# A change to a kernel

A Trainium2 kernel in raw Bass. Each change is traced through the code before it is run; then its result is given, and at the end why.

## The inputs

From the reference program:

~~~python
D_MODEL = 1024
BATCH = 1
SEQ = 1024
DEPTH = 1
DEC_BATCH = 8
DEC_SEQ = 1
PAST_LEN = 8192
PAGE_SIZE = 128
EPS = 1e-6
POOL_GROUPS = 4
POOL_IN = D_MODEL // 2
POOL_GC = POOL_IN // POOL_GROUPS
POOL_OUT_GC = D_MODEL // POOL_GROUPS
POOL_WINDOWS = (2, 4, 8, 16)
POOL_HIST = max(POOL_WINDOWS) - 1
RET_HEADS = 4
RET_DK = D_MODEL // 8
RET_DV = D_MODEL // RET_HEADS
RET_CHUNK = 128
ROPE_BASE = 10000.0
N_GROUPS = 4
EXPERTS_PER_GROUP = 8
N_EXPERTS = N_GROUPS * EXPERTS_PER_GROUP
TOP_K_EXPERT = 2
D_EXPERT = D_MODEL // 4
MOE_BLOCK = 128
QK_W = RET_HEADS * RET_DK
V_W = RET_HEADS * RET_DV
IN_SPLITS = (POOL_IN, POOL_IN + QK_W, POOL_IN + 2 * QK_W, POOL_IN + 2 * QK_W + V_W, POOL_IN + 2 * QK_W + V_W + D_MODEL)
IN_WIDTH = POOL_IN + 2 * QK_W + V_W + 2 * D_MODEL
kernel_name = 'hybrid_pool_retention_hmoe_step'
_drawn_inputs = setup_inputs
def setup_inputs(seed: int = 0) -> dict:
    key = jax.random.key(seed)
    ks = jax.random.split(key, 18)
    def nrm(k, shape, scale):
        return jax.random.normal(k, shape, jnp.float32) * scale
    return {
        'x_prompt': nrm(ks[0], (BATCH, SEQ, D_MODEL), 1.0),
        'x_sample': nrm(ks[1], (DEC_BATCH, DEC_SEQ, D_MODEL), 1.0),
        'state_pool': nrm(ks[2], (DEPTH, DEC_BATCH, POOL_HIST, POOL_IN), 1.0),
        'state_ret': nrm(ks[3], (DEPTH, DEC_BATCH, RET_HEADS, RET_DK, RET_DV), 0.5),
        'g_mix': 1.0 + nrm(ks[4], (DEPTH, D_MODEL), 0.05),
        'w_in': nrm(ks[5], (DEPTH, D_MODEL, IN_WIDTH), D_MODEL ** -0.5),
        'w_pool': nrm(ks[6], (DEPTH, POOL_GROUPS, POOL_GC, POOL_OUT_GC), POOL_GC ** -0.5),
        'pool_scale': 1.0 + nrm(ks[7], (DEPTH, D_MODEL), 0.1),
        'ret_gn': 1.0 + nrm(ks[8], (DEPTH, D_MODEL), 0.05),
        'w_out': nrm(ks[9], (DEPTH, D_MODEL, D_MODEL), D_MODEL ** -0.5),
        'g_ffn': 1.0 + nrm(ks[10], (DEPTH, D_MODEL), 0.05),
        'w_grp': nrm(ks[11], (DEPTH, D_MODEL, N_GROUPS), D_MODEL ** -0.5),
        'w_exp': nrm(ks[12], (DEPTH, D_MODEL, N_GROUPS, EXPERTS_PER_GROUP), D_MODEL ** -0.5),
        'w1': nrm(ks[13], (DEPTH, N_EXPERTS, D_MODEL, D_EXPERT), D_MODEL ** -0.5),
        'w3': nrm(ks[14], (DEPTH, N_EXPERTS, D_MODEL, D_EXPERT), D_MODEL ** -0.5),
        'w2': nrm(ks[15], (DEPTH, N_EXPERTS, D_EXPERT, D_MODEL), D_EXPERT ** -0.5),
        'g_final': 1.0 + nrm(ks[16], (D_MODEL,), 0.05),
    }
def setup_inputs(seed=0):
    import zlib
    import numpy as np
    out = dict(_drawn_inputs(seed))
    spreads = {}
    factors = {}
    for name, (base, spread) in spreads.items():
        noise = np.random.default_rng([zlib.crc32(name.encode()), seed]).standard_normal(out[name].shape)
        drawn = base * np.exp(spread * noise) if base else spread * noise
        out[name] = __import__('jax').numpy.asarray(drawn.astype(out[name].dtype))
    for name, factor in factors.items():
        out[name] = (out[name] * factor).astype(out[name].dtype)
    return out
~~~

## The kernel

This version passes the check below. Parts that the changes do not touch are left out, as marked.

~~~python
from contextlib import ExitStack
import numpy as np
import concourse.bass as bass
from concourse import mybir
F32 = mybir.dt.float32
F32R = mybir.dt.float32r
BF16 = mybir.dt.bfloat16
I32 = mybir.dt.int32
U32 = mybir.dt.uint32
ALU = mybir.AluOpType
ACT = mybir.ActivationFunctionType
AX = mybir.AxisListType.X
P = 128
D = 1024
KT = D // P
SEQ, NB, NTOK = 1024, 8, 1032
# ... lines 17 to 19 left out
H = 4
DV = 256
# ... lines 22 to 27 left out
SPILL = 16
# ... lines 29 to 84 left out
QMASK = TILE + 2 * NT
KMASK = QMASK + NB * 32
IOTA = KMASK + NB
MISC = IOTA + SPILL + 4
class Region:
    def __init__(self, nc, start, size):
        self.nc, self.at, self.end, self.where = nc, start, start + size, {}
    def place(self, name, shape, dtype):
        t = self.nc.alloc_sbuf_tensor_at(name, list(shape), dtype, offset=self.at)
        self.where[name] = self.at
# ... lines 95 to 113 left out
def newton_rsqrt(steps, eng, half, y, t, rounds=3):
    for r in range(rounds):
        steps.do(eng.tensor_scalar(t, y, y, half, ALU.mult, ALU.mult))
        last = eng.tensor_scalar(y, t, 1.5, y, ALU.add, ALU.mult)
# ... lines 118 to 129 left out
def step_kernel(nc, x_prompt, x_sample, state_pool, state_ret, g_mix, w_in, w_pool, pool_scale, ret_gn,
                w_out, g_ffn, w_grp, w_exp, w1, w3, w2, g_final, c_cs, c_hc, c_misc,
                y_prompt, y_sample, pool_p, ret_p, pool_s, ret_s):
# ... lines 133 to 139 left out
    with ExitStack() as ctx:
        def sem(name):
            return ctx.enter_context(nc.semaphore(name))
        banks = [ctx.enter_context(nc.psum_tensor(f"bank{i}", [P, 512], F32)) for i in range(8)]
# ... lines 144 to 147 left out
        misc = whole.place("misc", [P, MISC], F32)
# ... lines 149 to 156 left out
        wvg_raw = nc.alloc_sbuf_tensor_at("wvg_raw", [P, 3, KT, DV], F32, offset=at_vg)
# ... lines 158 to 165 left out
        rb = Region(nc, at_small, whole.end - at_small)
# ... lines 167 to 170 left out
        state_hi, state_lo = (rb.place(f"state_{n}", [P, DV], F32R) for n in ("hi", "lo"))
        rb.at = at_hc + H * HCW * 4
        queries_f = [nc.alloc_sbuf_tensor_at(f"queries{i}", [P, P], F32, offset=rb.where[f"qx_lo{i}"]) for i in range(2)]
        gn_b = rb.place("gn_b", [P, DV], F32)
        v_lo = rb.place("v_lo", [P, DV], F32R)
        kz_lo = [rb.place(f"kz_lo{i}", [P, P], F32R) for i in range(2)]
        scm_lo = [rb.place(f"scm_lo{i}", [P, P], F32R) for i in range(2)]
        scores_f = [nc.alloc_sbuf_tensor_at(f"scores{i}", [P, P], F32, offset=rb.where[f"scm_lo{i}"]) for i in range(2)]
        line = [rb.place(f"line{i}", [P, SPAN + 1], F32) for i in range(3)]
        qT = rb.place("qT", [P, NTOK], F32)
        kT = rb.place("kT", [P, NTOK], F32)
# ... lines 182 to 187 stand in the diff
        ps_b = rb.place("ps_b", [P, DV], F32)
        vb = [rb.place(f"v{i}", [P, DV], F32R) for i in range(2)]
# ... lines 190 to 197 left out
        qm = rb.place("qm", [P, NB, 32], F32)
        ps32 = rb.place("ps32", [P, 32], F32)
        line_hi, line_lo = (nc.alloc_sbuf_tensor_at(f"line_{n}", [P, SPAN + 1], F32R, offset=rb.where[at])
                            for n, at in (("hi", "line0"), ("lo", "line1")))
        wp_hi, wp_lo = (nc.alloc_sbuf_tensor_at(f"wp_{n}", [P, DV], F32R, offset=rb.where[at])
                        for n, at in (("hi", "wp"), ("lo", "ps_b")))
        hist = nc.alloc_sbuf_tensor_at("hist", [P, P], F32, offset=rb.where["scm1"])
        kblk = nc.alloc_sbuf_tensor_at("kblk", [P, NB, P], F32R, offset=rb.where["line2"])
        kw = nc.alloc_sbuf_tensor_at("kw", [P, P], F32, offset=rb.where["line2"])
        ks = nc.alloc_sbuf_tensor_at("ks", [P, P], F32R, offset=rb.where["kz0"])
        vs = nc.alloc_sbuf_tensor_at("vs", [P, DV], F32R, offset=rb.where["v0"])
        rot = nc.alloc_sbuf_tensor_at("rot", [P, TC], F32, offset=rb.where["line2"])
# ... lines 210 to 212 left out
        mT = [[rh.place(f"mT_{n}{i}", [P, KT, P], F32R) for n in ("hi", "lo")] for i in range(2)]
        mi = [nc.alloc_sbuf_tensor_at("mixed_in0", [P, D], F32, offset=at_raw),
              rh.place("mixed_in1", [P, D], F32)]
        rw = Region(nc, at_W, 2 * 3 * KT * (P + DV) * 4)
        wo = [[rw.place(f"wo_{n}{k}", [P, D], F32R) for n in ("hi", "lo")] for k in range(KT)]
        rc = Region(nc, at_small, whole.end - at_small)
        xr = [rc.place(f"x_again{i}", [P, D], F32) for i in range(2)]
        wo_raw = [nc.alloc_sbuf_tensor_at(f"wo_raw{k}", [P, D], F32, offset=at) for k, at in zip(range(3, KT), [
            rb.where["line0"], rc.where["x_again1"]] + [rw.where[f"wo_lo{k}"] for k in range(5, KT)])]
# ... lines 222 to 226 left out
        slot_hot = nc.alloc_sbuf_tensor_at("slot_hot", [P, NT, 2, P], BF16, offset=rc.at)
# ... lines 228 to 232 left out
        planes = nc.alloc_sbuf_tensor_at("planes", [P, NT, 2, 2, NE], BF16, offset=rc.at)
        rc.at += NT * 2 * 2 * NE * 2
        rc.at = max(rc.at, at_small + 4 * (3 * D + 2 * D + 4 * D + 4 * FE + 5 * FE))
# ... lines 236 to 328 left out
        def head_col(j):
            return small[:, NOW + j:NOW + j + 1]
# ... lines 331 to 336 left out
        ss_in = [sem(f"sample_state_in{i}") for i in range(2)]
        ss_out = [sem(f"sample_state_out{i}") for i in range(2)]
# ... lines 339 to 370 left out
        by_sp = {n: sem(n) for n in ("head_stored",)}
        S = {**by_pe, **by_act, **by_dve, **by_pool, **by_sp}
# ... lines 373 to 378 left out
        def after(n):
            return max(n, 0) + 1 if isinstance(n, int) else n + 1
        def carried(eng, who):
            eng.sem_inc(carrier[who], 1)
# ... lines 383 to 391 left out
        def load_piece(eng, q, h, n):
            eng.wait_ge(S["w_lo"], after(n - 2))
# ... lines 394 to 413 left out
        WOUT0 = 18 * H
        def load_wout(eng, q):
            eng.wait_ge(S["w_lo"], after(WOUT0 + q - 2))
# ... lines 417 to 421 left out
        def round_wout_rest(act, ks):
            for k in ks:
                act.wait_ge(wo_in[k - 3], 32 if k < 6 else 16)
                act.activation(wo[k][0][:, :], wo_raw[k - 3][:, :], ACT.Copy).then_inc(S["w_hi"], 1)
        def low_wout_rest(dve, i):
            for k in (3 + i,) if i < 3 else (6, 7):
                dve.wait_ge(S["w_hi"], after(WOUT0 + 6 + k - 2))
                dve.tensor_tensor(wo[k][1][:, :], wo_raw[k - 3][:, :], wo[k][0][:, :], ALU.subtract)\
                    .then_inc(S["w_lo"], 1)
# ... lines 431 to 435 left out
        def low_wout(dve, q):
            dve.tensor_tensor(wout_half(q, 1), raw[q % 3][:, :], wout_half(q, 0), ALU.subtract)\
                .then_inc(S["w_lo"], 1)
# ... lines 439 to 502 left out
        GAINS = 16 * (1 + NB)
# ... lines 504 to 508 left out
        def rows_of(n):
            return slice(0, SR if n == SAMPLES else P)
# ... lines 511 to 516 left out
        def load_mixed(sp, t):
            s = t % 2
            if t >= 2:
                sp.wait_ge(S["ct_mm"], after(2 * (t - 1)))
            sp.wait_ge(mix_out[s], 16 * ((5 - s) * (H - 1) + 1) + 16 * (t // 2))
            if t == CH:
                sp.dma_start(mi[s][0:NB, :], mixed_d[SEQ:NTOK, :]).then_inc(mi_in[s], 16)
            else:
                sp.dma_start(mi[s][:, :], mixed_d[t * P:(t + 1) * P, :]).then_inc(mi_in[s], 16)
        def load_x(sp, t):
            s = t % 2
            if t == 1:
                sp.wait_ge(S["w_lo"], after(WOUT0 + 8))
            if t >= 2:
                sp.wait_ge(S["x2_done"], after(2 * (t - 1)))
            if t == CH:
                sp.dma_start(xr[s][0:NB, :], x_s).then_inc(xr_in[s], 16)
            else:
                sp.dma_start(xr[s][:, :], x_p[t * P:(t + 1) * P, :]).then_inc(xr_in[s], 16)
        def first_loads_c(sp, i):
            if i == 0:
                sp.wait_ge(S["qk_ev"], after(6 * H))
                sp.wait_ge(S["pool_ready"], after(H))
                load_wout_rest(sp, range(3, 5))
                sp.wait_ge(S["w_lo"], after(WOUT0 + 6))
# ... lines 542 to 550 stand in the diff
            elif i == 3:
                router_loads(sp)
        def router_loads(sp):
            sp.wait_ge(S["skv_mm"], after(4 * H))
            sp.dma_start(gffn_b[:, :], g_ffn[0:1, :].to_broadcast([P, D])).then_inc(route_in, 16)
# ... lines 556 to 559 left out
        def stage_c_sp(sp):
            for t in range(2, CH + 1):
                if t < CH:
                    load_mixed(sp, t + 1)
                load_x(sp, t)
            def weights(b, s, g):
                if is_first(b, 2):
                    sp.wait_ge(S["wo_used"], after(b + 1))
                elif is_first(b, 3):
                    sp.wait_ge(S["w_mm"], after(NT))
                    sp.wait_ge(xg_in[0], 16)
                elif is_first(b, 4):
                    sp.wait_ge(S["h2_done"], after(NT))
                    sp.wait_ge(x2_out, 16 * (NT + 1))
                else:
                    sp.wait_ge(S["up_used"], after(KT * (b - SLOTS + 1)))
                    if not isinstance(b, int):
                        carried(sp, "sp")
# ... lines 578 to 580 left out
                if not is_first(b, SLOTS + 1):
                    sp.wait_ge(S["down_used"], after(4 * (b - SLOTS)))
                    if not isinstance(b, int):
                        carried(sp, "sp")
                down_weights(sp, expert_of((s - 1) % ROUND, g - (s == 0)), (s - 1) % SLOTS)
            sp.dma_start(gfin_b[:, :], g_final.unsqueeze(0).to_broadcast([P, D])).then_inc(gains_in, 16)
# ... lines 587 to 589 left out
            def more(b, i):
                sp.wait_ge(S["down_used"], after(4 * b))
                carried(sp, "sp")
# ... lines 593 to 631 left out
        def stage_c_act(act):
# ... lines 633 to 747 left out
            for n, (kind, i) in enumerate(ORDER):
                if kind == "tile":
                    act.wait_ge(rows_in[i], 32)
                elif kind == "block":
# ... lines 752 to 755 left out
                act.activation(junk_f[rows_of(n), 0:tile_of(n).shape[1]], tile_of(n), ACT.Square, scale=D ** -0.5,
# ... lines 757 to 765 left out
        def three(pe, out, lhs, rhs, first, last):
            pe.matmul(out, lhs[0], rhs[0], start=first, stop=False)
            pe.matmul(out, lhs[0], rhs[1], start=False, stop=False)
            return pe.matmul(out, lhs[1], rhs[0], start=False, stop=last)
        def mixed_over(pe, t):
            s = t % 2
            for b in range(2):
# ... lines 773 to 777 left out
                else:
                    pe.wait_ge(S["m_lo"], after(2 * (t - 1) + b + 1))
                for j in range(4):
                    mm = pe.transpose(turned_mixed(t, b)[:, j * P:(j + 1) * P],
                                      mi[s][:, (4 * b + j) * P:(4 * b + j + 1) * P], ident)
                mm.then_inc(S["ct_mm"], 1)
        def stage_c_pe(pe, last_samples):
# ... lines 785 to 800 stand in the diff
                if ks[0] == 0:
                    pe.wait_ge(S["m_lo"], after(2 * CH + 2))
                    pe.wait_ge(S["x2_done"], after(2 * (CH - 1)))
                for k in ks:
                    for wi in range(2):
                        for n in halves:
                            mm = pe.matmul(banks[4 + n][:, :], mT[0][0][:, k, :], wo[k][wi][:, n * 512:(n + 1) * 512],
                                           start=(k == 0 and wi == 0), stop=(k == KT - 1 and wi == 1))
                return mm
            def x2_over(t, b):
# ... lines 811 to 813 left out
                if t == CH and b == 1:
                    pe.wait_ge(S["m_lo"], after(2 * CH + 1))
                    out = banks[0]
                m = columns(t)
                for j in range(4):
                    k = 4 * b + j
                    mm = pe.transpose(out[:, j * m:(j + 1) * m], x2[0:m, t, k * P:(k + 1) * P], ident[0:m, 0:m])
                mm.then_inc(S["t2_mm"], 1)
            def router(t):
# ... lines 823 to 828 left out
                for k in range(KT):
                    mm = pe.matmul(banks[7][0:columns(t), at:at + 36], h2T[t % 2][:, k, 0:columns(t)], wr[:, k, :],
                                   start=(k == 0), stop=(k == KT - 1))
                mm.then_inc(S["l_mm"], 1)
            def count(t):
# ... lines 834 to 836 left out
                mm = pe.matmul(banks[7][:, at:at + NE], count_b[:, 0, :], both_b[:, t, :], start=True, stop=(t == 0))
                if t > 0:
                    pe.wait_ge(S["before_done"], after(t))
                    mm = pe.matmul(banks[7][:, at:at + NE], count_b[:, 1, :], before_b[:, t, :], start=False, stop=True)
                mm.then_inc(S["count_mm"], 1)
            def listing(t):
                pe.wait_ge(S["hot_done"], after(t + 1))
                for j in range(2):
                    for a in range(2):
                        mm = pe.matmul(banks[2][:, 0:NE], slot_hot[:, t, j, :], planes[:, t, a, j, :],
                                       start=(t + j + a == 0), stop=(t == CH and j + a == 2))
                if t == CH:
                    mm.then_inc(S["list_mm"], 1)
# ... lines 850 to 905 left out
            def spill_list():
                pe.wait_ge(S["spill_hot"], after(1))
                for i in range(2 * NT):
                    mm = pe.matmul(banks[0][:, 0:6 * SPILL], ov_hot[:, i, :], ov_planes[:, i, :], start=(i == 0),
                                   stop=(i == 2 * NT - 1))
                mm.then_inc(S["spill_mm"], 1)
            def x_over(b, slot, used):
                pe.wait_ge(xg_in[slot], 16 * used)
                view = xg[slot][:, :].rearrange("p (d k) -> p k d", k=KT)
                for n in range(2):
                    pe.wait_ge(S["xT_lo_ev"], after(2 * (b - 1) + n + 1))
                    for j in range(4):
                        mm = pe.transpose(banks[n][:, j * P:(j + 1) * P], view[:, 4 * n + j, :], ident)
                    mm.then_inc(S["xt2_mm"], 1)
            def up(b, slot, s2, ks=range(KT)):
                pe.wait_ge(S["a_done"], after(b - 1))
                out = banks[2 + s2][:, :].rearrange("p (j f) -> p j f", j=2)
                for k in ks:
# ... lines 924 to 927 left out
                    mm = three(pe, out, [t[:, k, :] for t in xT[s2]], [w13_hi[:, k, :, :], w13_lo[slot][:, :, k, :]],
                               k == 0, k == KT - 1)
                    mm.then_inc(S["up_used"], 1)
            def a_over(b, s2):
# ... lines 932 to 934 left out
                for i in range(2):
                    mm = pe.transpose(banks[4][:, i * P:(i + 1) * P], view[:, i, :], ident)
                mm.then_inc(S["at_mm"], 1)
            def down(b, slot, s2, js=range(4)):
# ... lines 939 to 942 left out
                for j in js:
# ... lines 944 to 946 left out
                    mm = three(pe, down_bank(b, q), [t[:, i, :] for t in aT[s2]],
                               [high_of_down(b)[:, j, :], w2_lo[slot][:, i, q * 512:(q + 1) * 512]], i == 0, i == 1)
                    mm.then_inc(S["down_used"], 1)
            def weight_list():
                pe.wait_ge(S["hot_done"], after(NT + 1))
                for i in range(2 * NT):
                    mm = pe.matmul(banks[7][:, 0:3 * NE], slot_hot[:, i // 2, i % 2, :],
                                   w_planes[:, i, :, :].rearrange("p a e -> p (a e)"), start=(i == 0),
                                   stop=(i == 2 * NT - 1))
                mm.then_inc(S["list_mm"], 1)
# ... lines 957 to 986 left out
        def low_mixed(dve, t):
            s = t % 2
            for b in range(2):
                dve.wait_ge(S["m_hi"], after(2 * t + b + 1))
                at = (slice(None), slice(4 * b, 4 * b + 4), slice(None))
                dve.tensor_tensor(mT[s][1][at].rearrange("p k n -> p (k n)"), turned_mixed(t, b),
                                  mT[s][0][at].rearrange("p k n -> p (k n)"), ALU.subtract)\
                    .then_inc(S["m_lo"], 1)
        def low_samples(dve):
            for b in range(2):
# ... lines 997 to 999 left out
                dve.tensor_tensor(own[:, :, 32:32 + NB], turned_b[:, :, 0:NB], own[:, :, 0:NB], ALU.subtract)\
                    .then_inc(S["m_lo"], 1)
        def stage_c_dve(dve, front, finish_samples, finish_samples_rest):
# ... lines 1003 to 1102 left out
            for t in range(1, NT):
# ... lines 1104 to 1108 left out
                if t == 1:
# ... lines 1110 to 1112 left out
                    dve.wait_ge(S["head_stored"], after(H))
# ... lines 1114 to 1228 left out
            def same_rows():
                st.do(dve.tensor_reduce(row_of, misc[0:SR, IDENT:IDENT + SR].rearrange("p (r i) -> p r i", i=8),
                                        AX, ALU.add))
                dve.tensor_copy(same_row, row_of.unsqueeze(2).to_broadcast([SR, NB, 8])).then_inc(S["rows_known"], 1)
# ... lines 1233 to 1361 left out
        def stage_c_pool(pool):
# ... lines 1363 to 1366 left out
            for t in range(NT):
# ... lines 1368 to 1377 left out
                if t == CH:
                    pool.dma_start(h2_d[SEQ:NTOK, :], h2[s][0:NB, :]).then_inc(h2_out[s], 16)
                    pool.dma_start(sum_d[SEQ:NTOK, :], x2[0:NB, t, :]).then_inc(x2_out, 16)
# ... lines 1381 to 1468 left out
            def more(b, i):
# ... lines 1470 to 1476 left out
                carried(pool, "pool")
# ... lines 1478 to 1498 left out
        def _(sp):
# ... lines 1500 to 1513 left out
            sp.dma_start(xall[0:P - NB, CH, :], x_p[LAST:SEQ, :]).then_inc(rows_in[CH], 16)
            sp.dma_start(xall[P - NB:P, CH, :], x_s).then_inc(rows_in[CH], 16)
            sp.dma_start(cs[:, :, :], c_cs).then_inc(turns_in, 16)
            sp.dma_start(misc[:, P:MISC], c_misc[:, P:MISC]).then_inc(heads_in, 16)
# ... lines 1518 to 1522 left out
            def states(d, h, g):
                return d[0, 2 * g:2 * g + 2, bass.ds(h, 1)].rearrange("b a d v -> d (b a) v")
# ... lines 1525 to 1550 stand in the diff
                for s, v in ((ss_out[0], 32), (ss_out[1], 32), (st_out, 16), (u_out, 32)):
                    sp.wait_ge(s, v * h + v)
                    carried(sp, "sp")
                sp.sem_inc(S["head_stored"], 1)
            def pool_loads(h, first):
                if not first:
                    sp.wait_ge(S["o_mm"], after(8 * h))
                    carried(sp, "sp")
                    sp.wait_ge(S["wp_ready"], after(h))
                    carried(sp, "sp")
                    sp.wait_ge(S["so_mm"], after(4 * h - 3))
                    carried(sp, "sp")
                    sp.wait_ge(S["sgn_done"], after(9 * h))
                    carried(sp, "sp")
                sp.dma_start(hist[0:NB * HIST, :], state_pool[0].rearrange("b r c -> (b r) c")
# ... lines 1566 to 1569 left out
                for row, dst in ((pool_scale, ps_b), (ret_gn, gn_b)):
                    sp.dma_start(dst[:, :], row[0:1, bass.ds(h * DV, DV)].to_broadcast([P, DV])).then_inc(misc_in, 16)
            def head(h, first, last):
# ... lines 1573 to 1581 left out
                if not last:
# ... lines 1583 to 1587 left out
                if not first:
                    sp.wait_ge(S["so_mm"], after(4 * h))
                    carried(sp, "sp")
                for g in range(2):
                    load_states(h, g)
                sp.wait_ge(S["ut_ev"], after(h + 1))
                carried(sp, "sp")
# ... lines 1595 to 1604 left out
        def round_piece(act, q, h, n):
            if isinstance(h, int) and h == 0 and q >= 6:
                act.wait_ge(wvg_in[(q - 6) // 4], 16)
                if q == 14:
                    act.wait_ge(S["w_lo"], after(6))
# ... lines 1610 to 1623 left out
        def _(act):
# ... lines 1625 to 1654 left out
            def between_u(n):
# ... lines 1656 to 1664 left out
                elif n == 2:
# ... lines 1666 to 1673 left out
            def head(h, first, last):
                act.wait_ge(S["v_mm"], after(9 * h))
                for n in range(3):
# ... lines 1677 to 1692 left out
                    else:
                        act.activation(line[0][:, HIST + 2 * TC:HIST + SEQ], bank[:, 0:TC - NB], ACT.Copy)
                        act.activation(line[0][:, HIST + SEQ + HIST:SPAN:16], bank[:, TC - NB:TC], ACT.Copy)\
# ... lines 1696 to 1700 left out
                act.activation(tail[:, :, 0:HIST], banks[4][:, 0:NB * HIST].rearrange("p (b s) -> p b s", b=NB),
                               ACT.Copy).then_inc(S["hist_ev"], 1)
                act.wait_ge(S["ut_mm"], after(h + 1))
                act.wait_ge(S["head_stored"], after(h))
                act.activation(uout[:, :, :], banks[5][:, 0:2 * P].rearrange("p (a n) -> p a n", a=2), ACT.Copy)\
                    .then_inc(S["ut_ev"], 1)
                act.wait_ge(S["now_ready"], after(h + 1))
# ... lines 1708 to 1714 stand in the diff
                        act.activation(kz[c % 2][:, :], banks[4][:, 0:P], ACT.Identity, scale=head_col(0))\
                            .then_inc(S["kz_ev"], 1)
                    else:
                        act.activation(ks[:, :], banks[4][:, 0:P], ACT.Copy, scale=P ** -0.5).then_inc(S["kz_ev"], 1)
                    if 1 <= c <= 6:
                        if c == 1:
                            act.wait_ge(S["uqk_mm"], after(9 * h + 9))
                        if not last:
# ... lines 1723 to 1726 left out
                    if c < 2:
                        act.wait_ge(S["so_mm"], after(4 * h))
# ... lines 1729 to 1735 left out
                    else:
                        act.activation(vs[64:P, :], banks[2][64:P, 0:DV], ACT.Copy)
                        act.activation(vs[32:64, :], banks[2][64:Q3, 0:DV], ACT.Copy).then_inc(S["v_ev"], 1)
                        if last:
# ... lines 1740 to 1747 left out
        def sample_bank(h):
            return banks[7 if isinstance(h, int) and h == H - 1 else 6]
        @block.tensor
        def _(pe):
# ... lines 1752 to 1757 left out
            def h_over(g, ks):
                for t in range(3 * g, 3 * g + 3) if g < 2 else (CH, 6, 7):
                    if ks[0] == 0:
                        pe.wait_ge(S["normed"], after((t if g < 2 else CH) + 1))
                    at = (t % 3) * P if t < CH else 2 * P - (P - NB)
                    for k in ks:
                        pe.wait_ge(S["h_lo"], after(KT * g + k - 5))
                        mm = pe.transpose(turned(g, k)[:, at:at + P], xall[:, t, k * P:(k + 1) * P], ident)
                        if t % 3 == 2 if g < 2 else t == 7:
                            mm.then_inc(S["xt_mm"], 1)
                    if g == 0 and ks[0] == 0:
                        idle_first(3)
            def quarter(i):
                return slice(Q3, P) if i == 0 else slice(64, Q3)
# ... lines 1772 to 1777 stand in the diff
                    mm.then_inc(S["skv_mm"], 1)
                def read(g):
# ... lines 1780 to 1790 stand in the diff
                elif 3 <= n <= 6:
                    if n == 3:
# ... lines 1793 to 1796 left out
                        pooled = sample_bank(h)[Q3:P, DV:2 * DV]
                        if h == H - 1:
                            pe.matmul(pooled, ps32[:, :], wp[:, :], start=True, stop=True)
                        else:
# ... lines 1801 to 1808 stand in the diff
                        idle_first(6)
                        h_over(0, range(0, 6))
                        h_over(0, range(6, KT))
                    elif i in (2, 5):
                        h_over(1 if i == 2 else 2, range(0, 6))
                    elif i in (3, 6):
# ... lines 1815 to 1817 left out
                    elif i >= 2:
# ... lines 1819 to 1821 left out
                    for k in range(KT):
                        if tc == 0 and k % 4 == 0:
                            pe.wait_ge(S["w_lo"], after(2 * j + k // 4 + 1))
                        if j == 0:
                            pe.wait_ge(S["h_lo"], after(KT * tc + k + 1))
                        mm = three(pe, out, [w[:, j, k, :] for w in wuqk],
                                   [x[:, k, tc * TC:(tc + 1) * TC] for x in hT], k == 0, k == KT - 1)
                    mm.then_inc(S["uqk_mm"], 1)
                    if i == 6:
                        pe.wait_ge(misc_in, 80)
                        pe.transpose(banks[4][:, 0:NB * HIST], hist[0:NB * HIST, :],
                                     ident[0:NB * HIST, 0:NB * HIST]).then_inc(S["ht_mm"], 1)
            def head(h, first):
                if first:
                    first_products()
                for n in range(9 if not first else 0):
# ... lines 1838 to 1841 left out
                    elif n < 5:
# ... lines 1843 to 1845 left out
                    if tc == 0:
                        pe.wait_ge(S["w_lo"], after(18 * h + 2 * (j + 1)))
                    out = banks[n % 2][:, 0:TC]
                    for k in range(KT):
                        mm = three(pe, out, [w[:, j, k, :] for w in wuqk],
                                   [x[:, k, tc * TC:(tc + 1) * TC] for x in hT], k == 0, k == KT - 1)
                    mm.then_inc(S["uqk_mm"], 1)
                    if n == 7:
                        pe.wait_ge(misc_in, 80 * h + 80)
                        pe.wait_ge(S["kz_ev"], after(9 * h))
                        pe.transpose(banks[4][:, 0:NB * HIST], hist[0:NB * HIST, :],
                                     ident[0:NB * HIST, 0:NB * HIST]).then_inc(S["ht_mm"], 1)
# ... lines 1858 to 1875 left out
                def project(c, ks=range(KT)):
# ... lines 1877 to 1881 left out
                    else:
                        if c == 0:
                            pe.wait_ge(S["w_lo"], after(18 * h + 18))
# ... lines 1885 to 1887 left out
                    if c == CH:
                        gates = gates[:, :].rearrange("p (a n) -> p a n", a=2)
                        for k in range(KT):
                            x = hs[:, HSTEP * k:HSTEP * k + P]
                            for wi in range(2):
                                first, last = k == 0 and wi == 0, k == KT - 1 and wi == 1
# ... lines 1894 to 1900 left out
                    for k in ks:
                        x = [t[:, k, at:at + P] for t in hT]
                        for xi, wi in ((0, 0), (0, 1), (1, 0)):
                            first, last = k == 0 and xi + wi == 0, k == KT - 1 and xi == 1
# ... lines 1905 to 1952 left out
        def low_piece(dve, q, first=False):
            _, (hi, lo), (k, w) = piece(q, 0)
            src = first_raw(q) if first else raw[q % 3]
            dve.tensor_tensor(lo, src[:, :].rearrange("p (k n) -> p k n", k=k), hi, ALU.subtract)\
                .then_inc(S["w_lo"], 1)
        def low_in_place(dve, q):
            j, k = (q - 6) // 4, 2 * ((q - 6) % 4)
            dve.tensor_tensor(wvg[1][:, j, k:k + 2, :], wvg_raw[:, j, k:k + 2, :], wvg[0][:, j, k:k + 2, :],
                              ALU.subtract).then_inc(S["w_lo"], 1)
        @block.vector
        def _(dve):
# ... lines 1964 to 2008 left out
            def between_qk(n):
                if n == 1:
                    low_group(1, range(4, KT))
                elif n == 2:
# ... lines 2013 to 2016 left out
                elif n == 3:
# ... lines 2018 to 2020 left out
                elif n > 3:
                    for q in (range(6, 12), range(12, 14))[n - 4]:
                        low_first(q)
            def finish(h, c):
                r = slice(0 if c < CH else Q3, P)
# ... lines 2026 to 2028 left out
                else:
                    dve.wait_ge(S["so_mm"], after(4 * h + 4))
                dve.wait_ge(S["sig_done"], after(9 * h + c + 1))
                dve.wait_ge(S["sum_done"], after(9 * h + c))
                bank = banks[6] if c < CH else sample_bank(h)
                o = bank[r, 0:DV]
                if c == CH:
                    steps.do(dve.tensor_copy(onorm[r, :], bank[64:Q3, 0:DV]))
                    carried(dve, "dve")
                    steps.do(dve.tensor_tensor(onorm[r, :], o, onorm[r, :], ALU.add))
                    carried(dve, "dve")
# ... lines 2040 to 2043 left out
                carried(dve, "dve")
# ... lines 2045 to 2048 left out
            def finish_rest(h, c):
                r = slice(0 if c < CH else Q3, P)
# ... lines 2051 to 2058 left out
                dve.wait_ge(S["sgn_done"], after(9 * h + c + 1))
                dve.tensor_tensor(onorm[r, :], onorm[r, :], sgn[s][r], ALU.mult).then_inc(S["on_ready"], 1)
            def update(h, g):
# ... lines 2062 to 2068 stand in the diff
                if not first:
                    def lows(g):
                        for q in range(6 + 3 * g, 9 + 3 * g):
                            dve.wait_ge(S["w_hi"], after(18 * h + q + 1))
                            low_piece(dve, q)
                    lows(0)
# ... lines 2075 to 2081 stand in the diff
                    dve.wait_ge(misc_in, 80 * h + 80)
                    dve.tensor_copy(small[:, NOW:NOW + 8], head_tab(HC0, 8)).then_inc(S["now_ready"], 1)
                for n in range(3, 9):
# ... lines 2085 to 2092 left out
                    at = slice(tc * TC, (tc + 1) * TC)
                    dve.tensor_tensor(dst[:, at], bank[:, 0:TC], cs[:, 0, at], ALU.mult)
                    dve.tensor_tensor(rot[0:64, :], bank[64:P, 0:TC], cs[64:P, 1, at], ALU.mult)
                    steps.do(dve.tensor_tensor(rot[64:P, :], bank[0:64, 0:TC], cs[0:64, 1, at], ALU.mult))
# ... lines 2097 to 2104 stand in the diff
                        finish(h - 1, CH)
                    elif n == 7:
                        now_columns()
# ... lines 2108 to 2110 left out
                def low_k(c):
                    dve.wait_ge(S["kz_ev"], after(9 * h + c + 1))
                    dve.scalar_tensor_tensor(out=kz_lo[c % 2][:, :], in0=banks[4][:, 0:P], scalar=head_col(0),
                                             in1=kz[c % 2][:, :], op0=ALU.mult, op1=ALU.subtract)
                def low_v(c):
                    dve.wait_ge(S["v_ev"], after(9 * h + c + 1))
                    dve.tensor_tensor(v_lo[:, :], banks[2 + c % 2][:, 0:DV], vb[c % 2][:, :], ALU.subtract)
# ... lines 2118 to 2131 left out
                def pool_sums():
# ... lines 2133 to 2142 left out
                    steps.do(dve.scalar_tensor_tensor(
                        out=line[1][:, HIST:SPAN], in0=src[:, HIST:SPAN], scalar=head_col(3), in1=u[:, HIST:SPAN],
                        op0=ALU.mult, op1=ALU.subtract))
                    ins = dve.tensor_copy(ps32[:, 24:32], line[1][:, HIST + SEQ + HIST:SPAN:16])
                    if last:
                        ins.then_inc(S["pool_ready"], 1)
                def pooled_weights():
                    dve.wait_ge(misc_in, 80 * h + 80)
                    if last:
# ... lines 2152 to 2156 left out
                def pool_halves():
                    at = slice(HIST, HIST + SEQ)
# ... lines 2159 to 2162 left out
                def sample_queries():
                    dve.tensor_tensor(qm[:, :, :], qT[:, SEQ:NTOK].unsqueeze(2).to_broadcast([P, NB, 32]),
                                      misc[:, QMASK:QMASK + NB * 32].rearrange("p (b j) -> p b j", b=NB), ALU.mult)
                def grow_state(c):
                    dve.wait_ge(S["kv_mm"], after(8 * h + c + 1))
                    if c == 0:
                        dve.wait_ge(S["head_stored"], after(h))
                        ins = dve.tensor_copy(state[:, :], banks[7][:, 0:DV])
                    else:
                        dve.wait_ge(S["state_new"], after(8 * h + c))
                        ins = dve.scalar_tensor_tensor(out=state[:, :], in0=state[:, :], scalar=head_col(1),
                                                       in1=banks[7][:, 0:DV], op0=ALU.mult, op1=ALU.add)
                    ins.then_inc(S["state_new"], 1)
                def state_halves(c):
# ... lines 2177 to 2182 stand in the diff
                            pooled_weights()
                        pool_sums()
                        if not last:
                            pooled_weights()
# ... lines 2187 to 2192 stand in the diff
                    if 1 <= c <= 6:
                        dve.wait_ge(S["w_hi"], after(18 * (h + 1) + c))
                        if not last:
                            low_piece(dve, c - 1)
                        else:
                            low_wout(dve, c - 1)
                    if c == CH:
# ... lines 2200 to 2212 stand in the diff
                            .then_inc(S["gates_sum"], 1)
                    if c > 0:
                        grow_state(c - 1)
                        if c < CH:
                            low_v(c)
                        if c == CH and last:
# ... lines 2219 to 2229 stand in the diff
                    if c == 0:
                        low_v(0)
                        if not last:
                            pool_halves()
                        if not first:
                            finish_rest(h - 1, CH)
            head(0, True, False)
# ... lines 2237 to 2246 stand in the diff
            pool.dma_start(misc[:, 0:P], c_misc[:, 0:P]).then_inc(const_in, 16)
            pool.dma_start(gmix[0:KT, :], g_mix[0].rearrange("(k p) -> k p", p=P)).then_inc(const_in, 16)
            begin(pool, by_pool)
            def head(h):
                pool.wait_ge(misc_in, 80 * h + 80)
                carried(pool, "pool")
                for c in range(NT + 1):
                    if c < NT:
                        s = c % 2
                        pool.wait_ge(S["sig_done"], after(9 * h + c + 1))
                        carried(pool, "pool")
# ... lines 2258 to 2264 left out
                    carried(pool, "pool")
                    if c1 >= 2:
                        pool.wait_ge(mix_out[s], 16 * ((5 - s) * h + (c1 - 2) // 2 + 1))
                        carried(pool, "pool")
                    pool.tensor_tensor(mixed[s][:, :], onorm[:, :], pgate[:, :], ALU.add).then_inc(S["sum_done"], 1)
                    pool.wait_ge(S["sum_done"], after(9 * h + c1 + 1))
                    carried(pool, "pool")
# ... lines 2272 to 2276 left out
                for s in range(2):
                    pool.wait_ge(mix_out[s], 16 * (5 - s) * (h + 1))
                    carried(pool, "pool")
# ... lines 2280 to 2282 left out
_INS = ['x_prompt', 'x_sample', 'state_pool', 'state_ret', 'g_mix', 'w_in', 'w_pool', 'pool_scale', 'ret_gn',
        'w_out', 'g_ffn', 'w_grp', 'w_exp', 'w1', 'w3', 'w2', 'g_final']
_OUTS = [(1, SEQ, D), (NB, 1, D), (1, 1, HIST, 512), (1, 1, H, P, DV), (1, NB, HIST, 512), (1, NB, H, P, DV)]
# ... lines 2286 to 2297 left out
        args.append(nc.dram_tensor(name, a.shape, _mybir.dt.from_np(a.dtype), kind="ExternalInput").ap())
    for i, shape in enumerate(_OUTS):
# ... lines 2300 to 2303 left out
~~~

## The check

Each version is built for the chip and then run in the instruction-level simulator with its race detector on. The run must end, and the outputs must be finite and agree with the reference within bounds. A version can fail by a data race, a semaphore race, a deadlock, NaN or inf, wrong values, a read of memory that it has not written, or a refusal by the build. The simulator fills memory that was never written with NaN and refuses most reads of bytes that still belong to an earlier tile.

## Change 1, to the kernel above

~~~diff
--- before.py
+++ after.py
@@ -182,6 +182,10 @@
         qx = [rb.place(f"qx{i}", [P, P], F32R) for i in range(2)]
         state = rb.place("state", [P, DV], F32)
         sst = [rb.place(f"sample_state{i}", [P, 2, DV], F32) for i in range(2)]
+        sst += [nc.alloc_sbuf_tensor_at(f"sample_state{i}", [P, 2, DV], F32, offset=rb.where[at])
+                for i, at in ((2, "state_hi"), (3, "v_lo"))]
+        assert rb.where["state_lo"] == rb.where["state_hi"] + 4 * DV
+        assert rb.where["kz_lo0"] == rb.where["v_lo"] + 4 * DV and rb.where["kz_lo1"] == rb.where["kz_lo0"] + 4 * P
         wp = rb.place("wp", [P, DV], F32)
         wp_raw = nc.alloc_sbuf_tensor_at("wp_raw", [P, DV], F32, offset=rb.where["qx0"])
         hs = rb.place("hs", [P, HS], F32R)
@@ -542,9 +546,9 @@
                 load_mixed(sp, 0)
                 sp.wait_ge(S["v_mm"], after(9 * H))
                 load_wout_rest(sp, range(5, KT))
+                load_mixed(sp, 1)
             elif i == 1:
                 load_x(sp, 0)
-                load_mixed(sp, 1)
             elif i == 2:
                 load_mixed(sp, 2)
                 load_x(sp, 1)
@@ -785,16 +789,19 @@
             def out_product(t, ks):
                 s = t % 2
                 if ks[0] == 0:
-                    pe.wait_ge(S["m_lo"], after(2 * t + 2))
+                    pe.wait_ge(S["m_lo"], after(2 * t + (1 if t == 0 else 2)))
                     pe.wait_ge(S["x2_done"], after(2 * (t - 1)))
-                for k in ks:
-                    if t == 0:
-                        pe.wait_ge(S["w_lo"], after(WOUT0 + (2 * k + 2 if k < 3 else 4 + k)))
-                    for xi, wi in ((0, 0), (0, 1), (1, 0)):
-                        for n in range(2):
-                            mm = pe.matmul(banks[4 - 2 * s + n][:, :], mT[s][xi][:, k, :],
-                                           wo[k][wi][:, n * 512:(n + 1) * 512], start=(k == 0 and xi + wi == 0),
-                                           stop=(k == KT - 1 and xi == 1))
+                for ns in ((0,), (1,)) if t == 0 and ks[0] == 0 else ((0, 1),):
+                    if ns == (1,):
+                        pe.wait_ge(S["m_lo"], after(2))
+                    for k in ks:
+                        if t == 0 and 0 in ns:
+                            pe.wait_ge(S["w_lo"], after(WOUT0 + (2 * k + 2 if k < 3 else 4 + k)))
+                        for xi, wi in ((0, 0), (0, 1), (1, 0)):
+                            for n in ns:
+                                mm = pe.matmul(banks[4 - 2 * s + n][:, :], mT[s][xi][:, k, :],
+                                               wo[k][wi][:, n * 512:(n + 1) * 512], start=(k == 0 and xi + wi == 0),
+                                               stop=(k == KT - 1 and xi == 1))
                 if ks[-1] == KT - 1:
                     mm.then_inc(S["w_mm"], 1)
             def sample_product(ks, halves):
@@ -1525,26 +1532,24 @@
             def store_states(h, g):
                 sp.wait_ge(S["s_upd"], after(4 * h + g + 1))
                 carried(sp, "sp")
-                sp.dma_start(states(ret_s, h, g), sst[g % 2][:, :, :]).then_inc(ss_out[g % 2], 16)
+                sp.dma_start(states(ret_s, h, g), sst[g][:, :, :]).then_inc(ss_out[g % 2], 16)
             def load_states(h, g):
                 if g >= 2:
-                    sp.wait_ge(S["so_mm"], after(4 * h + g - 1))
+                    sp.wait_ge(ss_in[g % 2], 32 * h + 16)
                     carried(sp, "sp")
-                    sp.wait_ge(ss_out[g % 2], 32 * h + 16)
-                    carried(sp, "sp")
-                sp.dma_start(sst[g % 2][:, :, :], states(state_ret, h, g)).then_inc(ss_in[g % 2], 16)
+                sp.dma_start(sst[g][:, :, :], states(state_ret, h, g)).then_inc(ss_in[g % 2], 16)
             def tail(h, between):
                 between(0)
                 sp.wait_ge(S["state_new"], after(8 * h + 8))
                 carried(sp, "sp")
                 sp.dma_start(ret_p[0, 0, bass.ds(h, 1)].rearrange("a d v -> (a d) v"), state[:, :])\
                     .then_inc(st_out, 16)
+                load_states(h, 2)
+                load_states(h, 3)
                 between(1)
                 store_states(h, 0)
                 store_states(h, 1)
                 between(2)
-                load_states(h, 2)
-                load_states(h, 3)
                 between(3)
                 store_states(h, 2)
                 store_states(h, 3)
@@ -1708,7 +1713,7 @@
                 for c in range(NT):
                     act.wait_ge(S["kt_mm"], after(9 * h + c + 1))
                     if c == 0:
-                        act.wait_ge(S["kblk_done"], after(h))
+                        act.wait_ge(S["kblk_done"], after(2 * h))
                     else:
                         act.wait_ge(S["kv_mm"], after(8 * h + c - 1))
                     if c < CH:
@@ -1772,6 +1777,8 @@
             def attend_samples(h, n):
                 def grow(g):
                     pe.wait_ge(S["s_upd"], after(4 * h + g - 1))
+                    if g == 2:
+                        pe.wait_ge(S["kblk_done"], after(2 * h + 2))
                     for i in range(2):
                         mm = pe.matmul(banks[2 + g % 2][:, i * DV:(i + 1) * DV], kblk[:, 2 * g + i, :], vs[:, :],
                                        start=True, stop=True)
@@ -1780,11 +1787,11 @@
                     pe.wait_ge(S["s_upd"], after(4 * h + g + 1))
                     for i in range(2):
                         b = 2 * g + i
-                        mm = pe.matmul(sample_bank(h)[quarter(i), 0:DV], qm[:, b, :], sst[g % 2][:, i, :],
+                        mm = pe.matmul(sample_bank(h)[quarter(i), 0:DV], qm[:, b, :], sst[g][:, i, :],
                                        start=(g == 0), stop=(g == NB // 2 - 1))
                     mm.then_inc(S["so_mm"], 1)
                 if n == 1:
-                    pe.wait_ge(S["kblk_done"], after(h + 1))
+                    pe.wait_ge(S["kblk_done"], after(2 * h + 1))
                     pe.wait_ge(S["v_ev"], after(9 * h + 9))
                     grow(0)
                     grow(1)
@@ -1801,8 +1808,9 @@
                             pe.matmul(pooled, ps32[:, :], wp_hi[:, :].bitcast(F32), start=True, stop=False)
                             pe.matmul(pooled, ps32[:, :], wp_lo[:, :].bitcast(F32), start=False, stop=True)
                     read(n - 3)
-                    if n <= 4:
-                        grow(n - 1)
+                    if n == 3:
+                        grow(2)
+                        grow(3)
             def first_products():
                 for i, (j, tc) in enumerate(FIRST):
                     if i == 0:
@@ -2062,7 +2070,7 @@
                 dve.wait_ge(S["skv_mm"], after(4 * h + g + 1))
                 dve.wait_ge(ss_in[g % 2], 32 * h + 16 * (g // 2) + 16)
                 dve.scalar_tensor_tensor(
-                    out=sst[g % 2][:, :, :], in0=sst[g % 2][:, :, :], scalar=head_col(2),
+                    out=sst[g][:, :, :], in0=sst[g][:, :, :], scalar=head_col(2),
                     in1=banks[2 + g % 2][:, :].rearrange("p (a n) -> p a n", a=2), op0=ALU.mult, op1=ALU.add)\
                     .then_inc(S["s_upd"], 1)
             def head(h, first, last):
@@ -2075,7 +2083,8 @@
                     update(h - 1, 0)
                     update(h - 1, 1)
                     lows(1)
-                    lows(2)
+                    update(h - 1, 2)
+                    update(h - 1, 3)
                 def now_columns():
                     dve.wait_ge(S["kz_ev"], after(9 * h))
                     dve.wait_ge(S["s_upd"], after(4 * h))
@@ -2097,8 +2106,8 @@
                     dve.tensor_tensor(dst[:, at], dst[:, at], rot[:, :], ALU.add).then_inc(S["qk_ev"], 1)
                     if first:
                         continue
-                    if n in (3, 4):
-                        update(h - 1, n - 1)
+                    if n == 3:
+                        lows(2)
                     elif n == 5:
                         lows(3)
                     elif n == 6:
@@ -2177,6 +2186,12 @@
                     dve.wait_ge(S["state_new"], after(8 * h + c + 1))
                     steps.do(dve.tensor_copy(state_hi[:, :], state[:, :]))
                     dve.tensor_tensor(state_lo[:, :], state[:, :], state_hi[:, :], ALU.subtract)
+                def sample_keys(which):
+                    at = slice(which[0], which[-1] + 1)
+                    shape = [P, len(which), P]
+                    return dve.tensor_tensor(kblk[:, at, :], ks[:, :].unsqueeze(1).to_broadcast(shape),
+                                             misc[:, KMASK + at.start:KMASK + at.stop].unsqueeze(2).to_broadcast(shape),
+                                             ALU.mult)
                 for c in range(NT):
                     if c == 0:
                         if last:
@@ -2187,6 +2202,8 @@
                     if c == CH - 1:
                         dve.tensor_copy(kw[:, :].rearrange("p (a n) -> p a n", a=4),
                                         kT[:, NTOK - 32:NTOK].unsqueeze(1).to_broadcast([P, 4, 32]))
+                    if c == 0:
+                        dve.wait_ge(S["head_stored"], after(h))
                     if c < CH:
                         low_k(c)
                         scores(c)
@@ -2200,13 +2217,14 @@
                         dve.wait_ge(S["kz_ev"], after(9 * h + 9))
                         steps.do(dve.scalar_tensor_tensor(out=ks[32:64, :], in0=banks[4][32:64, 0:P], scalar=P ** -0.5,
                                                           in1=ks[32:64, :], op0=ALU.mult, op1=ALU.subtract))
-                        dve.tensor_tensor(kblk[:, :, :], ks[:, :].unsqueeze(1).to_broadcast([P, NB, P]),
-                                          misc[:, KMASK:KMASK + NB].unsqueeze(2).to_broadcast([P, NB, P]), ALU.mult)
+                        sample_keys(range(0, NB // 2))
                         dve.wait_ge(S["v_ev"], after(9 * h + 9))
                         dve.tensor_tensor(vs[0:32, :], banks[2][64:Q3, 0:DV], vs[64:Q3, :], ALU.subtract)\
                             .then_inc(S["kblk_done"], 1)
                         if last:
                             low_mixed(dve, 0)
+                        else:
+                            sample_keys(range(NB // 2, NB)).then_inc(S["kblk_done"], 1)
                         dve.wait_ge(S["g_mm"], after(9 * h + 9))
                         steps.do(dve.tensor_copy(sg[0][Q3:P, :], banks[1][64:Q3, :]))
                         dve.tensor_tensor(sg[0][Q3:P, :], sg[0][Q3:P, :], banks[1][Q3:P, :], ALU.add)\
@@ -2219,11 +2237,15 @@
                             sample_queries()
                             update(h, 0)
                             update(h, 1)
-                            low_wout_rest(dve, 0)
-                            low_wout_rest(dve, 1)
+                            sample_keys(range(NB // 2, NB)).then_inc(S["kblk_done"], 1)
+                            for i in range(4):
+                                low_wout_rest(dve, i)
                         finish(h, c - 1)
                         if c < CH:
                             state_halves(c - 1)
+                        elif last:
+                            update(h, 2)
+                            update(h, 3)
                         finish_rest(h, c - 1)
                         if c == CH and not last:
                             sample_queries()
@@ -2237,10 +2259,6 @@
             for h in range(1, H - 1):
                 head(h, False, False)
             head(H - 1, False, True)
-            low_wout_rest(dve, 2)
-            low_wout_rest(dve, 3)
-            update(H - 1, 2)
-            update(H - 1, 3)
             stage_c_dve(dve, front, lambda: finish(H - 1, CH), lambda: finish_rest(H - 1, CH))
         @block.gpsimd
         def _(pool):
~~~

### Trace

1. Hunks in order.
 - SBUF: `sst[2]` over `state_hi`/`state_lo`, `sst[3]` over `v_lo`/`kz_lo0`/`kz_lo1`.
 - SP: `load_mixed(sp, 1)` moves from i=1 to i=0.
 - PE: `out_product(0)` is split by bank (4 first, then 5), with `m_lo` first at 1.
 - SP: `load_states`/`store_states` use `sst[g]`. Loads 2 and 3 go before `between(1)`; the `so_mm` and `ss_out` waits go, and an `ss_in` wait comes.
 - ACT, PE, DVE: `kblk_done` counts two per head.
 - PE: grow(2) and grow(3) both at n==3.
 - DVE: updates 2 and 3 come before the rotations (last head: inside c==CH). `lows(2)` moves to n==3, `sample_keys` writes kblk in halves, a `head_stored` wait is added at c==0, and all `low_wout_rest` calls come before `finish`.

2. Sizes. `[P, 2, DV]` F32 is 2048 bytes per partition. `state_hi`+`state_lo` is 1024+1024. `v_lo`+`kz_lo0`+`kz_lo1` is 1024+512+512 = 2048. The places are consecutive and the asserts repeat this. The F32R names are read only after DVE rewrites them. No allocation grows.

3. Next-head writers of these bytes. Head h+1 first writes them in `low_k(0)` (`kz_lo0`), then `low_v(0)`. In front stands `dve.wait_ge(S["head_stored"], after(h))`, which SP raises only after `ss_out[0]` and `ss_out[1]` reach 32h+32, so the stores have finished reading. PE's read(3) of `sst[3]` must also be over: `finish(h - 1, CH)` on DVE waits `so_mm` at `after(4h+4)` of the previous head, before the c loop. Both readers are closed.

4. Loads against the old readers. `load_states(h, 2)` follows `state_new` at `after(8h+8)`, raised by `grow_state(7)`, which waits `kv_mm` at `after(8h+8)`. Is v_lo free then? In the passing code `low_v(c)` rewrites v_lo after `grow_state(c-1)` and before `finish(h, c-1)`, so among printed waits `kv_mm` of c-1 is what frees v_lo. Matmuls complete in program order, as the Trainium skill's page on TensorE says, so this also holds if the v_lo reads are issued before that kv product. `kz_lo` is read by the kv product itself.

5. `state_hi`/`state_lo` are weaker. Their reader is the cross product of chunk 7. `state_halves(c - 1)` comes after `finish`, whose wait is hidden (presumably on `o_mm`), so the passing code does not prove that `kv_mm` follows the cross product. The PE lines are left out. If the cross product is issued before kv, the load is ordered; if after, it races. The printed lines show no such inversion. DVE's own last write, `state_halves(6)` at c==7, precedes `grow_state(7)` in order and is consumed by chunk 7.

6. Semaphore counts. `ss_in[0]` per head: load 0 gives 32h+16, load 2 gives 32h+32. Load 2 is issued only after SP has seen 32h+16, so update 0's wait cannot be filled by mixed increments. `ss_out[0]` now has stores 0 and 2 possibly in flight together, but the only remaining printed wait is the full 32h+32. For h=0 that is 32, for h=3 it is 128.

7. `kblk_done`. Each head makes two increments, both on DVE. PE waits 2h+1 for grow(0) and grow(1) (kblk 0..3) and 2h+2 for grow(2) (4..7); grow(3) follows. ACT at the next head's c==0 waits `after(2 * h)`: the second half has finished reading `ks`, which lies on kz0. h=0: `after(0)` is 1, the base. h=3: 7. Slices 0:4 and 4:8 have matching mask columns. On the last head the second half comes after updates 0 and 1; nothing printed rewrites `ks` between.

8. Does rot overwrite kblk? Both lie on line2. DVE now runs updates 2 and 3, waiting on `skv_mm` up to 4h+4, before the first rot write, so all four grows have read kblk. That is stronger than before.

9. Deadlock in a middle head. DVE order: lows(0), update 0, 1, lows(1), update 2, 3, then n=3. Update 2 needs grow(2), at PE n==3: s_upd 4h+1, kblk 2h+2, and read(0) needs s_upd 4h+1; all come earlier on DVE. grow(3) needs s_upd 4h+2. State loads 2 and 3 precede `between(1)` on SP, so they need no later low piece. Raw piece loads wait for the piece three back: a batch after lows(2) can wait until n==3 has run, and n==3 needs only the PE product and a bank ACT empties. ACT already waited `head_stored` before `now_ready` and kz, so the new DVE wait adds no cycle.

10. Last head. `low_wout_rest(0..3)` waits `w_hi` up to WOUT0+11. The k≥5 loads are issued in `between(0)` after `v_mm` 9H, and no wait on DVE's `finish(h,7)` is printed before ACT's rounding; ACT's order is left out. Updates 2 and 3 precede `stage_c_dve` as before, and grow(3) only moves earlier, so no cycle shows.

11. `load_mixed(1)` waits `mix_out[1]` ≥ 16·(4·3+1) = 208, chunk 1 of head 3, long before. Its target is in `rh`. The sample chunk projects from `hs`; `v_mm` at 9H follows the chunk 7 projections in PE order.

12. `out_product(0)`: the n=0 pass starts at `m_lo` 1, so only k<4 is ready. The first ks is left out; the `k < 3` weight grouping suggests a short one. Bank 5 waits for `m_lo` 2, and later ks inherit that. Accumulation in each bank still starts once at k=0, xi+wi=0, and the banks are distinct, so `start` clears nothing of the other.

13. Stage C overlays. `load_x(0)` fills `x_again0` at `at_small` in `between(1)`, while sst[2] is live, and `router_loads` follows after `skv_mm` 4H, before stores 2 and 3. Do these touch sst[2] or sst[3]? The places before `state_hi` are left out. wo_raw for k=4 already landed on `x_again1` after `qk_ev` 6H and `pool_ready`, while v_lo and kz_lo of the last head were live, so `x_again1` avoids those. That fits the turn table standing first. The place of `gffn_b` is not printed. Open, not a finding.

14. Weighing. Counts, halves, rot and next-head reuse all close. The riskiest access is the early DMA into `state_hi`/`v_lo`; `state_new` at `after(8h+8)` is the line that orders it, given a cross product before kv. No fault follows from the printed lines. A pass is the forecast, with a data race on the overlaid state buffers as the alternative.

Verdict before the run: it passes the check (chance of passing: 66 in 100).

### Result

The version passed the check. It also gave the right result on a Trainium2 chip.

## Why change 1 passed

A near version failed with a data race:

~~~text
PsumBankConflict: PSUM bank conflict (core 0): PE WRITE(bank5) and the earlier Activation READ(bank5) both use PSUM bank 5, partitions 0-31, and nothing orders them: the earlier instruction is Activation instruction #256 and engine PE is only synchronized with Activation instructions through #255.
Prior Instruction I-1768 : ACT Activation wait:S[w_mm]>=1 out=[dt.float32r@mT_hi0_126_set+512:[[1024, 128], [1, 512]]] in=[dt.float32@bank5_set:[[512, 128], [1, 512]], 0, 1, 0] func=ActivationFunctionType.Copy  update:S[m_hi]++1
[cut]
~~~

From that version to this one:

~~~diff
--- before.py
+++ after.py
@@ -790,16 +790,17 @@
                 s = t % 2
                 if ks[0] == 0:
-                    pe.wait_ge(S["m_lo"], after(2 * t + 1))
+                    pe.wait_ge(S["m_lo"], after(2 * t + (1 if t == 0 else 2)))
                     pe.wait_ge(S["x2_done"], after(2 * (t - 1)))
-                for k in ks:
-                    if k == KT // 2:
-                        pe.wait_ge(S["m_lo"], after(2 * t + 2))
-                    if t == 0:
-                        pe.wait_ge(S["w_lo"], after(WOUT0 + (2 * k + 2 if k < 3 else 4 + k)))
-                    for xi, wi in ((0, 0), (0, 1), (1, 0)):
-                        for n in range(2):
-                            mm = pe.matmul(banks[4 - 2 * s + n][:, :], mT[s][xi][:, k, :],
-                                           wo[k][wi][:, n * 512:(n + 1) * 512], start=(k == 0 and xi + wi == 0),
-                                           stop=(k == KT - 1 and xi == 1))
+                for ns in ((0,), (1,)) if t == 0 and ks[0] == 0 else ((0, 1),):
+                    if ns == (1,):
+                        pe.wait_ge(S["m_lo"], after(2))
+                    for k in ks:
+                        if t == 0 and 0 in ns:
+                            pe.wait_ge(S["w_lo"], after(WOUT0 + (2 * k + 2 if k < 3 else 4 + k)))
+                        for xi, wi in ((0, 0), (0, 1), (1, 0)):
+                            for n in ns:
+                                mm = pe.matmul(banks[4 - 2 * s + n][:, :], mT[s][xi][:, k, :],
+                                               wo[k][wi][:, n * 512:(n + 1) * 512], start=(k == 0 and xi + wi == 0),
+                                               stop=(k == KT - 1 and xi == 1))
                 if ks[-1] == KT - 1:
                     mm.then_inc(S["w_mm"], 1)
~~~

The version holds at the first output product, where PE starts earlier than before. The message shows that ACT still reads bank 5 into `mT_hi0` at +512, which is k 4 to 7, block b = 1. Its `S[w_mm]>=1` is the base value, so this is likely tile 0. `out_product(0)` writes banks 4 and 5.

The near version began both at `after(2 * t + 1)`, which is `m_lo` 2 for tile 0. That count proves only that block 0 is split, since `low_mixed` raises `m_lo` once per block. The near version's wait at `after(2 * t + 2)` came only at `k == KT // 2`, after bank 5 had been written at k = 0. Hence the conflict on bank 5.

Now the pass `ns == (1,)` stands behind `pe.wait_ge(S["m_lo"], after(2))`, the value 3. In `low_mixed` the second increment follows `S["m_hi"], after(2 * t + b + 1)` with b = 1, so ACT's read has completed. Later tiles wait for `2 * t + 2` before writing anything.

The rule is in the message and in the Trainium skill's PSUM page: two engines on one bank and quadrant must be ordered. Starting bank 4 at `m_lo` 2 requires that block 1 not lie there; the message puts block 1 in bank 5. Where block 0 lies is not printed, but its reads are over at `m_lo` 2 in any case, and the passing run reports no conflict.

The trace in hindsight. The forecast was right. Step 12 was nearest: it saw that bank 5 waits for `m_lo` 2, but used the count for readiness of k and for accumulation flags. It did not ask who still reads bank 5, among others ACT's copy of the turned block, so the real risk was closed only in part. The counts recompute: `after(2 * h)` gives 1 and 7, `mix_out[1]` gives 208, the last `w_hi` is WOUT0+11, and `ss_out` ends at 128. Steps 5, 9, 10, 12 and 13 rested on left-out lines. The passing run reports no race for the cross product against the early load in step 5, or for the stage C overlays in step 13, and no deadlock for steps 9 and 10.

To carry over. When a matmul group is let start on a partial count, check for each PSUM bank it writes which engine still reads the bank's earlier contents, besides checking that the operands are ready. A wait placed at a later k does not protect the bank's earlier contents if the bank is already written at k = 0.
